# A change to a kernel

A Trainium2 kernel in Tile. Each change is traced through the code before it is run; then its result is given, and at the end why.

## The inputs

From the reference program:

~~~python
D_MODEL = 1024
BATCH = 1
SEQ = 512
DEPTH = 1
N_RET_HEADS = 8
RET_HEAD_DIM = D_MODEL // N_RET_HEADS
RET_WIDTH = N_RET_HEADS * RET_HEAD_DIM
RET_CHUNK = 128
ROPE_BASE = 10000.0
CONV_WIDTH = D_MODEL
CONV_GROUPS = 8
CONV_K = 3
FFN_HIDDEN = -(-8 * D_MODEL // (3 * 256)) * 256
EPS = 1e-6
N_MOD = 6
IN_SPLITS = [RET_WIDTH, RET_WIDTH, RET_WIDTH, RET_WIDTH,
             CONV_WIDTH, CONV_WIDTH, CONV_WIDTH,
             D_MODEL, D_MODEL]
IN_COLS = sum(IN_SPLITS)
kernel_name = "hybrid_retention_shortconv_block"
_drawn_inputs = setup_inputs
def setup_inputs(seed: int = 0) -> dict:
    key = jax.random.key(seed)
    ks = jax.random.split(key, 20)
    D = D_MODEL
    nrm = lambda k, shape, fan_in, s=1.0: s * jax.random.normal(k, shape, jnp.float32) * fan_in ** -0.5
    x = jax.random.normal(ks[0], (BATCH, SEQ, D), jnp.float32)
    c = jax.random.normal(ks[1], (BATCH, D), jnp.float32)
    positions = jnp.broadcast_to(jnp.arange(SEQ, dtype=jnp.int32)[None, :], (BATCH, SEQ))
    return {
        "x": x,
        "c": c,
        "positions": positions,
        "ada_w": nrm(ks[2], (DEPTH, D, N_MOD * D), D, 0.1),
        "ada_b": 0.02 * jax.random.normal(ks[3], (DEPTH, N_MOD * D), jnp.float32),
        "norm_mix_g": 1.0 + 0.02 * jax.random.normal(ks[4], (DEPTH, D), jnp.float32),
        "w_in": nrm(ks[5], (DEPTH, D, IN_COLS), D),
        "conv_w": nrm(ks[6], (DEPTH, CONV_K, CONV_WIDTH), CONV_K),
        "ret_w_out": nrm(ks[7], (DEPTH, RET_WIDTH, D), RET_WIDTH),
        "conv_w_out": nrm(ks[8], (DEPTH, CONV_WIDTH, D), CONV_WIDTH),
        "mix_w_out": nrm(ks[9], (DEPTH, D, D), D),
        "norm_ffn_g": 1.0 + 0.02 * jax.random.normal(ks[10], (DEPTH, D), jnp.float32),
        "ffn_w_gate": nrm(ks[11], (DEPTH, D, FFN_HIDDEN), D),
        "ffn_w_up": nrm(ks[12], (DEPTH, D, FFN_HIDDEN), D),
        "ffn_w_down": nrm(ks[13], (DEPTH, FFN_HIDDEN, D), FFN_HIDDEN),
        "final_norm_g": 1.0 + 0.02 * jax.random.normal(ks[14], (D,), jnp.float32),
    }
def setup_inputs(seed=0):
    import zlib
    import numpy as np
    out = dict(_drawn_inputs(seed))
    spreads = {}
    factors = {'ada_b': 3.287,
     'norm_mix_g': 8.0,
     'ret_w_out': 2.746,
     'norm_ffn_g': 64.0,
     'final_norm_g': 8.292}
    for name, (base, spread) in spreads.items():
        noise = np.random.default_rng([zlib.crc32(name.encode()), seed]).standard_normal(out[name].shape)
        drawn = base * np.exp(spread * noise) if base else spread * noise
        out[name] = __import__('jax').numpy.asarray(drawn.astype(out[name].dtype))
    for name, factor in factors.items():
        out[name] = (out[name] * factor).astype(out[name].dtype)
    return out
~~~

## The kernel

This version passes the check below.

~~~python
import math
from contextlib import ExitStack
import numpy as np
import concourse.bass as bass
import concourse.tile as tile
from concourse import mybir
from concourse.masks import make_identity
from concourse._compat import with_exitstack
F32 = mybir.dt.float32
F32R = mybir.dt.float32r
BF16 = mybir.dt.bfloat16
I32 = mybir.dt.int32
AF = mybir.ActivationFunctionType
ALU = mybir.AluOpType
AX = mybir.AxisListType
P = 128
S = 512
D = 1024
H = 8
KT = D // P
NT = S // P
FFN = 2816
NF = FFN // P
EPS = 1e-6
TWOPI = 2.0 * math.pi
MAGIC = 1.5 * 2.0**23
HALF = 0.4999999
COL = {n: i * D for i, n in enumerate(("q", "k", "v", "g", "b", "c", "u", "ga", "gb"))}
ADA = {n: i * D for i, n in enumerate(("sh_m", "sc_m", "gt_m", "sh_f", "sc_f", "gt_f"))}
def inv_two_pi_parts():
    from fractions import Fraction
    rest = Fraction("0.15915494309189533576888376337251436203445964574045644874766734405889679763")
    parts = []
    for _ in range(5):
        m, e = math.frexp(float(rest))
        p = math.ldexp(round(m * 4096), e - 12)
        parts.append(p)
        rest -= Fraction(p)
    return parts
class InTurn:
    def __init__(self, tc, engine):
        self.tc, self.engine, self.strict, self.last = tc, engine, False, None
    def __getattr__(self, name):
        op = getattr(self.engine, name)
        def run(*args, **kw):
            if self.strict and self.last is not None:
                with self.tc.issue_after(self.last.ins):
                    self.last = op(*args, **kw)
            else:
                self.last = op(*args, **kw)
            return self.last
        return run
@with_exitstack
def block_kernel(ctx, tc, x, c, positions, ada_w, ada_b, norm_mix_g, w_in, conv_w, ret_w_out,
                 conv_w_out, mix_w_out, norm_ffn_g, ffn_w_gate, ffn_w_up, ffn_w_down,
                 final_norm_g, inv_freq, decay, out):
    nc = tc.nc
    pe, vec, act, pool = (InTurn(tc, e) for e in (nc.tensor, nc.vector, nc.scalar, nc.gpsimd))
    mm, transpose = pe.matmul, pe.transpose
    cp = ctx.enter_context(tc.tile_pool(name="cp", bufs=1))
    hp = ctx.enter_context(tc.tile_pool(name="hp", bufs=1))
    wp = ctx.enter_context(tc.tile_pool(name="wp", bufs=4))
    tp = ctx.enter_context(tc.tile_pool(name="tp", bufs=32))
    sp = ctx.enter_context(tc.tile_pool(name="sp", bufs=4))
    ps = ctx.enter_context(tc.tile_pool(name="ps", bufs=4, space=bass.MemoryType.PSUM))
    def slot(name, dt=F32, shape=None):
        return tp.tile(shape or [P, S], dt, tag="slot", name=name)
    def scr(name, dt=F32, shape=None):
        return tp.tile(shape or [P, S], dt, tag="scr", bufs=12, name=name)
    def misc(name, dt=F32):
        return tp.tile([P, S], dt, tag="misc", bufs=6, name=name)
    def acc(name):
        return ps.tile([P, S], F32, tag="acc", bufs=4, name=name)
    def aux(name, shape=None):
        return ps.tile(shape or [P, S], F32, tag="aux", bufs=2, name=name)
    def pv(name):
        return ps.tile([P, S], F32, tag="pv", bufs=2, name=name)
    def load_raw(src, k0, nk, n0, nn, name):
        t = wp.tile([P, nk, nn], F32, tag="raw", bufs=3, name=name)
        with tc.issue_after(load_raw.last.ins):
            load_raw.last = nc.sync.dma_start(
                t, src[k0 * P:(k0 + nk) * P, n0:n0 + nn].rearrange("(k p) n -> p k n", p=P))
        return t
    def split(view, shape, name, eng=None):
        hi = wp.tile(shape, F32R, tag="hi", name=name + "_h")
        act.copy(hi, view)
        lo = wp.tile(shape, F32R, tag="lo", name=name + "_l")
        (eng or vec).tensor_tensor(lo, view, hi.bitcast(F32), ALU.subtract)
        return hi, lo
    def split_act(src, name, hi=None, lo=None, eng=None):
        hi = slot(name + "_h", F32R) if hi is None else hi
        lo = slot(name + "_l", F32R) if lo is None else lo
        act.copy(hi, src)
        (eng or vec).tensor_tensor(lo, src, hi.bitcast(F32), ALU.subtract)
        return hi, lo
    def mm3(o, wh, wl, xh, xl, first, last):
        mm(o, lhsT=wl, rhs=xh, start=first, stop=False)
        mm(o, lhsT=wh, rhs=xl, start=False, stop=False)
        mm(o, lhsT=wh, rhs=xh, start=False, stop=last)
    small = nc.gpsimd
    rows = cp.tile([P, P], F32, name="rows")
    vec.memset(rows, 0.0)
    R_ADA, R_GM, R_GF, R_CW = 0, 48, 56, 64
    small.dma_start(rows[0:48], ada_b.rearrange("o (r p) -> (o r) p", p=P))
    small.dma_start(rows[48:56], norm_mix_g.rearrange("o (r p) -> (o r) p", p=P))
    small.dma_start(rows[56:64], norm_ffn_g.rearrange("o (r p) -> (o r) p", p=P))
    small.dma_start(rows[64:88], conv_w.rearrange("o t (r p) -> (o t r) p", p=P))
    ident = cp.tile([P, P], F32, name="ident")
    make_identity(nc, ident)
    eps_t = cp.tile([P, 1], F32, name="eps_t")
    nc.gpsimd.memset(eps_t, EPS)
    ones32 = cp.tile([P, P], F32, name="ones32")
    nc.gpsimd.memset(ones32, 1.0)
    blk = cp.tile([P, P], F32, name="blk")
    nc.gpsimd.memset(blk, 0.0)
    nc.gpsimd.memset(blk[0:64, 0:64], 1.0)
    nc.gpsimd.memset(blk[64:128, 64:128], 1.0)
    HS = S // 2
    c_sb = cp.tile([P, KT], F32, name="c_sb")
    nc.sync.dma_start(c_sb, c.rearrange("o (p k) -> (o p) k", p=P))
    small = nc.gpsimd
    ivf = cp.tile([P, 1], F32, name="ivf")
    small.dma_start(ivf, inv_freq.rearrange("(f o) -> f o", o=1))
    posi = cp.tile([P, HS], I32, name="posi")
    for i in range(2):
        small.dma_start(posi[64 * i:64 * i + 64],
                        positions[0, HS * i:HS * (i + 1)].partition_broadcast(64))
    x2 = x[0].rearrange("(t p) (h n) -> t h p n", p=P, n=S)
    cs = cp.tile([P, KT], F32, name="cs")
    act.activation(cs, c_sb, AF.Silu)
    warm = cp.tile([P, 1], F32, name="warm")
    with tc.issue_after(act.last.ins):
        act.activation(warm, eps_t, AF.Sqrt)
    blkr = cp.tile([P, P], F32R, name="blkr")
    act.copy(blkr, blk)
    onesr = cp.tile([P, P], F32R, name="onesr")
    act.copy(onesr, ones32)
    vecs = []
    def rows_by_feature():
        tr = aux("tr_rows")
        transpose(tr[:, 0:P], rows, ident)
        vecs.append(cp.tile([P, P], F32, name="vecs"))
        act.copy(vecs[0], tr[:, 0:P])
    aw = ada_w[0].rearrange("(p k) n -> p k n", p=P)
    aw6 = ada_w[0].rearrange("(p k) (s n) -> p k s n", p=P, n=D)
    def ada_sum(pieces, n, name):
        a = sp.tile([P, n], F32, tag="adaacc", bufs=2, name=f"acc_{name}")
        for k, piece in enumerate(pieces):
            m = n // len(piece)
            for i, w in enumerate(piece):
                o = a[:, i * m:(i + 1) * m]
                if k == 0:
                    vec.tensor_scalar_mul(o, w, cs[:, 0:1])
                else:
                    vec.scalar_tensor_tensor(o, w, cs[:, k:k + 1], o, ALU.mult, ALU.add)
        return a
    mod = {}
    for f in ("m", "f"):
        mod["a_" + f] = cp.tile([P, KT], F32, name="a_" + f)
        mod["s_" + f] = cp.tile([P, KT], F32, name="s_" + f)
    ada_raw = {}
    ADA_PE = (0,)
    def ada_load(f, j, n):
        s0 = 0 if f == "m" else 3
        cols = slice(j * P, (j + n) * P)
        pieces = []
        if f == "m":
            raw = wp.tile([P, KT, 2, P], F32, tag="raw", bufs=3, name=f"ada_{f}{j}")
            for k in range(0, KT, 4):
                for i in range(2):
                    load_raw.last = nc.sync.dma_start(raw[:, k:k + 4, i],
                                                      aw6[:, k:k + 4, s0 + i, cols])
            pieces = [[raw[:, k].rearrange("p s n -> p (s n)")] for k in range(KT)]
        else:
            for k in range(0, KT, 4):
                raw = wp.tile([P, 4, 2, n * P], F32, tag="raw", bufs=3, name=f"ada_{f}{j}_{k}")
                for i in range(2):
                    load_raw.last = nc.sync.dma_start(raw[:, :, i], aw6[:, k:k + 4, s0 + i, cols])
                pieces += [[raw[:, q].rearrange("p s n -> p (s n)")] for q in range(4)]
        ada_raw[f, j] = pieces
    def mod_vecs(f, j, n):
        pieces = ada_raw.pop((f, j))
        pt = aux(f"mod_{f}{j}")
        if f == "m" and j in ADA_PE:
            for i in range(2):
                for k in range(KT):
                    mm(pt[:, i:i + 1], lhsT=pieces[k][0][:, i * P:(i + 1) * P], rhs=cs[:, k:k + 1],
                       start=k == 0, stop=k == KT - 1)
        else:
            a = ada_sum(pieces, 2 * n * P, f"{f}{j}")
            for i in range(2 * n):
                mm(pt[:, i:i + 1], lhsT=a[:, i * P:(i + 1) * P], rhs=ones32[:, 0:1],
                   start=True, stop=True)
        if not vecs:
            rows_by_feature()
        r0 = R_ADA + ADA["sc_" + f] // P + j
        r1 = R_ADA + ADA["sh_" + f] // P + j
        g0 = (R_GM if f == "m" else R_GF) + j
        av = mod["a_" + f][:, j:j + n]
        vec.tensor_tensor(av, pt[:, n:2 * n], vecs[0][:, r0:r0 + n], ALU.add)
        vec.scalar_tensor_tensor(av, av, 1.0, vecs[0][:, g0:g0 + n], ALU.add, ALU.mult)
        vec.tensor_tensor(mod["s_" + f][:, j:j + n], pt[:, 0:n], vecs[0][:, r1:r1 + n], ALU.add)
    def half_ss(part, s, h, name):
        junk = sp.tile([P, S], BF16, tag="junk", bufs=2, name=f"{name}_j{h}")
        act.activation(junk, part, AF.Square, accum_out=s[:, h:h + 1])
    def row_rstd(s, name):
        r = sp.tile([P, 1], F32, tag="rr", name=name + "_r")
        vec.tensor_tensor(r, s[:, 0:1], s[:, 1:2], ALU.add)
        act.activation(r, r, AF.Sqrt, scale=1.0 / D, bias=eps_t)
        vec.reciprocal(r, r)
        return r
    ang, angh, ah = misc("ang"), misc("angh", F32R), misc("ah")
    fr, fy, ft = misc("fr"), misc("fy"), misc("ft")
    ivp = inv_two_pi_parts()
    def to_frac(o, a, scale, n):
        pool.tensor_scalar(fy[:, 0:n], a, scale, MAGIC, ALU.mult, ALU.add)
        yield pool.tensor_scalar(fy[:, 0:n], fy[:, 0:n], 1.0, -MAGIC, ALU.mult, ALU.add)
        if scale != 1.0:
            pool.tensor_scalar(o, a, scale, 0.0, ALU.mult, ALU.add)
            a = o
        yield pool.tensor_tensor(o, a, fy[:, 0:n], ALU.subtract)
    def add_scaled(o, a, scale):
        pool.tensor_scalar(fy[:, 0:HS], a, scale, 0.0, ALU.mult, ALU.add)
        yield pool.tensor_tensor(o, o, fy[:, 0:HS], ALU.add)
    def rotary():
        pool.tensor_copy(ang[:, 0:HS], posi)
        yield pool.tensor_scalar(ang[:, 0:HS], ang[:, 0:HS], ivf, None, ALU.mult)
        act.copy(angh[:, 0:HS], ang[:, 0:HS])
        yield pool.tensor_copy(ah[:, 0:HS], angh[:, 0:HS].bitcast(F32))
        yield pool.tensor_tensor(ah[:, HS:S], ang[:, 0:HS], ah[:, 0:HS], ALU.subtract)
        f = fr[:, 0:HS]
        yield from to_frac(fr, ah, ivp[0], S)
        yield from to_frac(fr, fr, 1.0, S)
        yield from to_frac(ft, ah, ivp[1], S)
        yield pool.tensor_tensor(fr, fr, ft, ALU.add)
        yield from to_frac(ft[:, 0:HS], ah[:, 0:HS], ivp[2], HS)
        yield pool.tensor_tensor(f, f, ft[:, 0:HS], ALU.add)
        yield pool.tensor_tensor(f, f, fr[:, HS:S], ALU.add)
        yield from add_scaled(f, ah[:, HS:S], ivp[2])
        yield from add_scaled(f, ah[:, 0:HS], ivp[3])
        yield from add_scaled(f, ah[:, HS:S], ivp[3])
        yield from add_scaled(f, ah[:, 0:HS], ivp[4])
        yield from to_frac(f, f, 1.0, HS)
        yield pool.tensor_scalar(fr[:, HS:S], f, 1.0, 0.25, ALU.mult, ALU.add)
        yield from to_frac(fr[:, HS:S], fr[:, HS:S], 1.0, HS)
    rotary_steps = rotary()
    def rotary_on(n):
        for _ in range(n):
            if next(rotary_steps, None) is None:
                return
    wi = w_in[0]
    xs = [[None] * 2 for _ in range(NT)]
    w_raw = {}
    def x_load():
        for t in range(NT):
            xt = wp.tile([P, 2, S], F32, tag="hi", name=f"x_{t}")
            for h in range(2):
                xs[t][h] = xt[:, h]
                nc.sync.dma_start(xs[t][h], x2[t, h])
    def w_load(k):
        for n in "vkq":
            w_raw[n, k] = scr(f"w_{n}0_{k}", F32, [P, 2, 2 * P])
            load_raw.last = nc.sync.dma_start(
                w_raw[n, k], wi[k * P:(k + 2) * P, COL[n]:COL[n] + 2 * P].rearrange(
                    "(k p) n -> p k n", p=P))
    loads = [lambda: ada_load("m", 0, 1), x_load, lambda: w_load(0)]
    for k in range(1, KT):
        loads.append(lambda k=k: ada_load("m", k, 1))
        if k % 2 == 0:
            loads.append(lambda k=k: w_load(k))
    plan = [4, 6, 7, 9, 10, 12, 13, 13]
    pe.strict = pool.strict = True
    for fn in loads[:2]:
        fn()
    made = [2]
    ssq = sp.tile([P, NT, 2], F32, tag="ssq", bufs=1, name="ssq")
    r4 = sp.tile([P, NT], F32, tag="r4", bufs=1, name="r4")
    act.strict = vec.strict = True
    def x_squares(t):
        half_ss(xs[t][0], ssq[:, t], 0, f"n1_{t}")
        junk = sp.tile([P, S], BF16, tag="junk2", bufs=1, name=f"n1k_{t}")
        vec.scalar_tensor_tensor(junk, xs[t][1], 1.0, xs[t][1], ALU.mult, ALU.mult,
                                 accum_out=ssq[:, t, 1:2])
        vec.tensor_tensor(r4[:, t:t + 1], ssq[:, t, 0:1], ssq[:, t, 1:2], ALU.add)
    def x_sqrt(t):
        r = r4[:, t:t + 1]
        act.activation(r, r, AF.Sqrt, scale=1.0 / D, bias=eps_t)
    def x_scaled(t):
        r = r4[:, t:t + 1]
        vec.reciprocal(r, r)
        vec.tensor_scalar_mul(xs[t][0], xs[t][0], r)
    x_squares(0)
    x_squares(1)
    x_sqrt(0)
    x_scaled(0)
    x_squares(2)
    x_sqrt(1)
    x_scaled(1)
    x_squares(3)
    x_sqrt(2)
    x_sqrt(3)
    x_scaled(2)
    mod_vecs("m", 0, 1)
    x_scaled(3)
    rotary_on(1)
    Hh = hp.tile([P, KT, S], F32R, tag="Hh", name="Hh")
    Hl = hp.tile([P, KT, S], F32R, tag="Hl", name="Hl")
    grp = [("v", 0), ("v", 1), ("k", 0), ("k", 1), ("q", 0), ("q", 1)]
    gps = {}
    for i, g in enumerate(grp):
        gps[g] = acc(f"p_{g[0]}{g[1]}") if i < 4 else pv(f"p_{g[0]}{g[1]}")
    wt = {}
    hist = []
    PRE = (12, 4, 4, 4, 4, 4, 4, 4)
    W_POOL = [("q", 0)] + [(n, k) for k in (2, 4, 6) for n in "vkq"][:-2]
    ROT = (2, 3, 3, 3, 6, 7, 9)
    hlast = []
    def w_split(n, k):
        wt[n, k] = split_act(w_raw.pop((n, k)), "", slot(f"w_{n}0_{k}_h", F32R, [P, 2, 2 * P]),
                             slot(f"w_{n}0_{k}_l", F32R, [P, 2, 2 * P]),
                             pool if (n, k) in W_POOL else None)
    def ready(k):
        for fn in loads[made[0]:plan[k]]:
            fn()
        made[0] = max(made[0], plan[k])
        if k:
            mod_vecs("m", k, 1)
        if k == 0:
            for n in "vkq":
                w_split(n, k)
        tx = aux(f"tx_{k}")
        for t in range(NT):
            transpose(tx[:, t * P:(t + 1) * P],
                                xs[t][k // 4][:, (k % 4) * P:(k % 4 + 1) * P], ident)
        h32 = slot(f"h32_{k}")
        av, sv = mod["a_m"][:, k:k + 1], mod["s_m"][:, k:k + 1]
        act.activation(h32, tx, AF.Identity, scale=av, bias=sv)
        hist.append(act.copy(Hh[:, k, :], h32))
        hlast.append(vec.tensor_tensor(Hl[:, k, :], h32, Hh[:, k, :].bitcast(F32), ALU.subtract))
        if k % 2 and k + 1 < KT:
            for n in "vkq":
                w_split(n, k + 1)
    def products(k):
        ops = []
        for part in range(3):
            at = k == 0 and part == 0, k == KT - 1 and part == 2
            x = (Hl if part == 2 else Hh)[:, k, :]
            for n, i in grp:
                w = wt[n, k - k % 2][1 if part == 0 else 0][:, k % 2, :]
                if n == "v":
                    for t in range(2):
                        ts = slice((2 * i + t) * P, (2 * i + t + 1) * P)
                        ops.append((n, i, gps[n, i][:, 2 * t * P:2 * (t + 1) * P], x[:, ts], w,
                                    (at[0] and t == 0, at[1] and t == 1)))
                else:
                    ops.append((n, i, gps[n, i], w[:, i * P:(i + 1) * P], x, at))
        if k == KT - 1:
            ops.sort(key=lambda o: grp.index(o[:2]))
        return ops
    ready(0)
    act.strict = vec.strict = False
    with tc.issue_after(act.last.ins):
        rotary_on(2)
        for t in range(NT):
            act.mul(xs[t][1], xs[t][1], r4[:, t:t + 1])
    for k in range(KT):
        for i, (_, _, o, w, x, (first, last)) in enumerate(products(k)):
            if i == PRE[k] and k + 1 < KT:
                ready(k + 1)
                rotary_on(ROT[k])
            mm(o, lhsT=w, rhs=x, start=first, stop=last)
    rotary_on(100)
    pe.strict = pool.strict = False
    gate_w = {}
    def gate_split(p, i):
        if i == 0:
            gate_w[p] = load_raw(wi, 0, KT, COL["g"] + 2 * p * P, 2 * P, f"w_g{p}").rearrange(
                "p k (h e c) -> p k h e c", h=2, e=2)
        hi, lo = split(gate_w[p][:, :, :, i, :], [P, KT, 2, 64], f"w_g{p}{i}")
        gate_w[p, i] = [w.rearrange("p k h c -> p k (h c)") for w in (hi, lo)]
    with tc.issue_after(hist[-1].ins), tc.issue_after(hlast[-1].ins):
        for i in range(2):
            gate_split(0, i)
    with tc.issue_after(vec.last.ins):
        vec.tensor_scalar(fr, fr, HALF, -HALF, ALU.min, ALU.max)
    hist.append(act.last)
    later = []
    def after(n, fn):
        later.append([n, fn])
    def tick():
        due = [e for e in later if e[0] <= 1]
        later[:] = [[n - 1, fn] for n, fn in later if n > 1]
        for _, fn in due:
            fn()
    ropeC = cp.tile([P, S], F32, name="ropeC")
    ropeS = cp.tile([P, S], F32, name="ropeS")
    def rope_tables():
        for half in range(2):
            a0 = slice(half * 64, half * 64 + 64)
            for dup in range(2):
                o0 = slice(dup * 64, dup * 64 + 64)
                t0 = slice(half * HS, half * HS + HS)
                with tc.issue_after(hist[-1].ins):
                    act.activation(ropeC[o0, t0], fr[a0, HS:S], AF.Sin, scale=TWOPI)
                    act.activation(ropeS[o0, t0], fr[a0, 0:HS], AF.Sin,
                                   scale=TWOPI if dup == 0 else -TWOPI)
    def rope(pt, name):
        a = scr(name + "_a")
        b = scr(name + "_b")
        vec.tensor_tensor(a, pt, ropeC, ALU.mult)
        vec.tensor_tensor(b[0:64], pt[64:128], ropeS[64:128], ALU.mult)
        vec.tensor_tensor(b[64:128], pt[0:64], ropeS[0:64], ALU.mult)
        vec.tensor_tensor(a, a, b, ALU.add)
        return split_act(a, name)
    def value(pt, name, into, b):
        pt = pt.rearrange("p (q n) -> p q n", n=P)
        mean = sp.tile([P, NT], F32, tag="vm", name=name + "_m")
        vec.tensor_reduce(mean, pt, axis=AX.X, op=ALU.add)
        vec.tensor_scalar_mul(mean, mean, 1.0 / P)
        vc = scr(name + "_c", F32, [P, NT, P])
        vec.tensor_tensor(vc, pt, mean.unsqueeze(2).to_broadcast([P, NT, P]), ALU.subtract)
        into[b] = split_act(vc, name, slot(name + "_h", F32R, [P, NT, P]),
                            slot(name + "_l", F32R, [P, NT, P]))
    def value_proj(p, eng=None):
        raw = load_raw(wi, 0, KT, COL["v"] + 2 * p * P, 2 * P, f"w_v{p}")
        ws = [split(raw[:, 4 * s:4 * s + 4, :], [P, 4, 2 * P], f"w_v{p}{s}", eng) for s in range(2)]
        for b in range(2):
            pt = acc(f"p_v{p}{b}")
            for k in range(KT):
                wh, wl = (w[:, k % 4, :] for w in ws[k // 4])
                for t in range(2):
                    ts = slice((2 * b + t) * P, (2 * b + t + 1) * P)
                    o = pt[:, 2 * t * P:2 * (t + 1) * P]
                    mm(o, lhsT=Hl[:, k, ts], rhs=wh, start=k == 0 and t == 0, stop=False)
                    mm(o, lhsT=Hh[:, k, ts], rhs=wl, start=False, stop=False)
                    mm(o, lhsT=Hh[:, k, ts], rhs=wh, start=False, stop=k == KT - 1 and t == 1)
            yield b, pt
            tick()
    def fm_gemm(pt, wh, wl, Ah, Al, ts=slice(0, S)):
        for k in range(KT):
            xh, xl = (Ah[:, k, ts], Al[:, k, ts]) if Al is not None else Ah[k]
            kh, kl = (wh[k], wl[k]) if isinstance(wh, list) else (wh[:, k, :], wl[:, k, :])
            mm3(pt[:, ts], kh, kl, xh, xl, k == 0, k == KT - 1)
        return pt
    def proj(src, col, Ah, Al, name, eng=None):
        raw = load_raw(src, 0, KT, col, 2 * P, "w_" + name)
        for i in range(2):
            wh, wl = split(raw[:, :, i * P:(i + 1) * P], [P, KT, P], f"w_{name}{i}", eng)
            yield i, fm_gemm(acc(f"p_{name}{i}"), wh, wl, Ah, Al)
            tick()
    def gate_proj(p):
        for i in range(2):
            if p:
                gate_split(p, i)
            wh, wl = gate_w.pop((p, i))
            yield i, fm_gemm(acc(f"p_g{p}{i}"), wh, wl, Hh, Hl)
            tick()
    ret_in = [None] * H
    def retention(p, kk, qq, vv, gg):
        dec, ys, sm = {}, {}, {}
        yh = [scr(f"y{p}_{e}") for e in range(2)]
        sqs = {}
        def scores(u):
            i, j = divmod(u, NT)
            n = S - j * P
            if j == 0:
                dec[i] = misc(f"dec{2 * p + i}")
                with tc.issue_after(load_raw.last.ins):
                    nc.sync.dma_start(dec[i], decay[2 * p + i])
            st = aux(f"st{p}_{u}")
            mm3(st[:, 0:n], kk[i][0][:, j * P:(j + 1) * P], kk[i][1][:, j * P:(j + 1) * P],
                qq[i][0][:, j * P:], qq[i][1][:, j * P:], True, True)
            s32 = scr(f"sm{p}_{u}")
            vec.tensor_tensor(s32[:, 0:n], st[:, 0:n], dec[i][:, 0:n], ALU.mult)
            sh, sl = scr(f"sh{p}_{u}", F32R), scr(f"sl{p}_{u}", F32R)
            sm[u] = split_act(s32[:, 0:n], "", sh[:, 0:n], sl[:, 0:n])
        def values(u):
            i, j = divmod(u, NT)
            if j == 0:
                ys[i] = pv(f"y{p}{i}")
            vh, vl = (v[:, 2 * (j % 2) + i, :] for v in vv[j // 2])
            mm3(ys[i][:, j * P:], vh, vl, sm[u][0], sm[u][1], j == 0, j == NT - 1)
            if j == NT - 1:
                for e in range(2):
                    act.copy(yh[e][64 * i:64 * i + 64], ys[i][64 * e:64 * e + 64])
        def squares():
            sq = [scr(f"sq{p}{e}") for e in range(2)]
            for e in range(2):
                act.activation(sq[e], yh[e], AF.Square)
            vec.tensor_tensor(sq[0], sq[0], sq[1], ALU.add)
            sqs[0] = split_act(sq[0], "", scr(f"sq{p}_h", F32R), scr(f"sq{p}_l", F32R))
        rstd = [None]
        def variance():
            var = aux(f"var{p}")
            mm(var, lhsT=blkr, rhs=sqs[0][1], start=True, stop=False)
            mm(var, lhsT=blkr, rhs=sqs[0][0], start=False, stop=True)
            rstd[0] = scr(f"rstd{p}")
            act.activation(rstd[0], var, AF.Sqrt, scale=1.0 / P, bias=eps_t)
            vec.reciprocal(rstd[0], rstd[0])
            for e in range(2):
                yn = scr(f"yn{p}{e}")
                vec.tensor_tensor(yn, yh[e], gg[e], ALU.mult)
                vec.tensor_tensor(yn, yn, rstd[0], ALU.mult)
                ret_in[2 * p + e] = split_act(yn, f"ri{2 * p + e}")
        def step(u):
            if u < 8:
                scores(u)
            if u >= 1:
                values(u - 1)
        for u in range(9):
            after(2 + u, lambda u=u: step(u))
        after(11, squares)
        after(12, variance)
    for p in range(H // 2):
        kk, qq, vv, gg = {}, {}, {}, {}
        if p == 0:
            for i in range(2):
                value(gps["v", i], f"v{p}{i}", vv, i)
            rope_tables()
            for i in range(2):
                kk[i] = rope(gps["k", i], f"k{p}{i}")
            for i in range(2):
                qq[i] = rope(gps["q", i], f"q{p}{i}")
        else:
            for i, pt in value_proj(p, pool if p == 1 else None):
                value(pt, f"v{p}{i}", vv, i)
            for i, pt in proj(wi, COL["k"] + 2 * p * P, Hh, Hl, f"k{p}"):
                kk[i] = rope(pt, f"k{p}{i}")
            for i, pt in proj(wi, COL["q"] + 2 * p * P, Hh, Hl, f"q{p}"):
                qq[i] = rope(pt, f"q{p}{i}")
        retention(p, kk, qq, vv, gg)
        for i, pt in gate_proj(p):
            gg[i] = slot(f"g{p}{i}")
            act.activation(gg[i], pt, AF.Silu)
    conv_in = [None] * KT
    for p in range(KT // 2):
        cc, uu = {}, {}
        for i, pt in proj(wi, COL["c"] + 2 * p * P, Hh, Hl, f"c{p}"):
            cc[i] = scr(f"c{p}{i}")
            act.copy(cc[i], pt)
        for i, pt in proj(wi, COL["u"] + 2 * p * P, Hh, Hl, f"u{p}"):
            u = cc[i]
            vec.tensor_tensor(u, pt, cc[i], ALU.mult)
            f = 2 * p + i
            cw = [vecs[0][:, R_CW + 8 * t + f:R_CW + 8 * t + f + 1] for t in range(3)]
            cv = scr(f"cv{f}")
            vec.tensor_scalar_mul(cv, u, cw[2])
            vec.scalar_tensor_tensor(cv[:, 1:S], u[:, 0:S - 1], cw[1], cv[:, 1:S], ALU.mult,
                                     ALU.add)
            vec.scalar_tensor_tensor(cv[:, 2:S], u[:, 0:S - 2], cw[0], cv[:, 2:S], ALU.mult,
                                     ALU.add)
            uu[i] = cv
        for i, pt in proj(wi, COL["b"] + 2 * p * P, Hh, Hl, f"b{p}"):
            vec.tensor_tensor(uu[i], pt, uu[i], ALU.mult)
            conv_in[2 * p + i] = split_act(uu[i], f"ci{2 * p + i}")
    def ret_out(p):
        raw = wp.tile([P, KT, 2 * P], F32, tag="raw", bufs=3, name=f"w_ya{p}")
        src = ret_w_out[0, :, 2 * p * P:2 * (p + 1) * P].rearrange(
            "(q h e c) n -> h e c q n", h=2, e=2, c=64)
        dst = raw.rearrange("p (q e) n -> p e q n", e=2)
        for h in range(2):
            for e in range(2):
                load_raw.last = nc.sync.dma_start(dst[64 * h:64 * h + 64, e], src[h, e])
        for i in range(2):
            wh, wl = split(raw[:, :, i * P:(i + 1) * P], [P, KT, P], f"w_ya{p}{i}")
            yield i, fm_gemm(acc(f"p_ya{p}{i}"), wh, wl, ret_in, None)
            tick()
    m_a = [None] * KT
    merged = [None] * KT
    for p in range(KT // 2):
        sg = {}
        for i, pt in proj(wi, COL["ga"] + 2 * p * P, Hh, Hl, f"ga{p}"):
            sg[i] = scr(f"sga{p}{i}")
            act.activation(sg[i], pt, AF.Sigmoid)
        for i, pt in ret_out(p):
            vec.tensor_tensor(sg[i], pt, sg[i], ALU.mult)
            m_a[2 * p + i] = sg[i]
        ada_load("f", 2 * p, 2)
        mod_vecs("f", 2 * p, 2)
    gate = {}
    def gate_vec(name):
        gate[name] = [misc(f"{name}_{h}") for h in range(2)]
        for h in range(2):
            with tc.issue_after(load_raw.last.ins):
                nc.sync.dma_start(
                    gate[name][h],
                    ada_b[0, ADA[name] + h * S:ADA[name] + (h + 1) * S].partition_broadcast(P))
        for j in range(4):
            raw = wp.tile([P, KT, 2 * P], F32, tag="raw", bufs=3, name=f"ada_{name}{j}")
            col = ADA[name] + 2 * j * P
            load_raw.last = nc.sync.dma_start(raw, aw[:, :, col:col + 2 * P])
            a = ada_sum([[raw[:, k]] for k in range(KT)], 2 * P, f"{name}{j}")
            gh = sp.tile([P, 2 * P], F32R, tag="gh", bufs=1, name=f"gh_{name}{j}")
            gl = sp.tile([P, 2 * P], F32R, tag="gl", bufs=1, name=f"gl_{name}{j}")
            act.copy(gh, a)
            vec.tensor_tensor(gl, a, gh.bitcast(F32), ALU.subtract)
            pt = aux(f"gp_{name}{j}")
            mm(pt[:, 0:2 * P], lhsT=onesr, rhs=gl, start=True, stop=False)
            mm(pt[:, 0:2 * P], lhsT=onesr, rhs=gh, start=False, stop=True)
            gv = gate[name][j // 2][:, (j % 2) * 2 * P:(j % 2 + 1) * 2 * P]
            vec.tensor_tensor(gv, gv, pt[:, 0:2 * P], ALU.add)
    for p in range(KT // 2):
        sg = {}
        for i, pt in proj(wi, COL["gb"] + 2 * p * P, Hh, Hl, f"gb{p}"):
            sg[i] = scr(f"sgb{p}{i}")
            act.activation(sg[i], pt, AF.Sigmoid)
        for i, pt in proj(conv_w_out[0], 2 * p * P, conv_in, None, f"yb{p}"):
            f = 2 * p + i
            vec.tensor_tensor(sg[i], pt, sg[i], ALU.mult)
            vec.tensor_tensor(sg[i], sg[i], m_a[f], ALU.add)
            merged[f] = split_act(sg[i], f"mg{f}")
        if p == 1:
            gate_vec("gt_m")
    def tm_gemm(src, acts, k0, nk, h, groups, early, name):
        ws = []
        for kc in range(0, nk, 4):
            m = min(4, nk - kc)
            raw = load_raw(src, k0 + kc, m, h * S, S, f"w_{name}{h}_{kc}")
            for s in range(0, m, 2):
                ws.append(split(raw[:, s:s + 2, :], [P, 2, S], f"w_{name}{h}_{kc + s}"))
        def one(k, t):
            wh, wl = ws[k // 2][0][:, k % 2, :], ws[k // 2][1][:, k % 2, :]
            ah, al = acts[k]
            ts = slice(t * P, (t + 1) * P)
            mm(groups[t], lhsT=al[:, ts], rhs=wh, start=k == 0, stop=False)
            mm(groups[t], lhsT=ah[:, ts], rhs=wl, start=False, stop=False)
            mm(groups[t], lhsT=ah[:, ts], rhs=wh, start=False, stop=k == nk - 1)
        for k in range(early):
            for t in range(NT):
                one(k, t)
        for t in range(NT):
            for k in range(early, nk):
                one(k, t)
            yield t
    x1 = [[slot(f"x1_{t}_{h}") for h in range(2)] for t in range(NT)]
    with tc.issue_after(load_raw.last.ins):
        for t in range(NT):
            for h in range(2):
                nc.sync.dma_start(x1[t][h], x2[t, h])
    def add_gated(t, h, pt, g):
        d = scr(f"dx_{g}{t}{h}")
        vec.tensor_tensor(d, pt, gate[g][h], ALU.mult)
        vec.tensor_tensor(x1[t][h], x1[t][h], d, ALU.add)
    Gh = hp.tile([P, KT, S], F32R, tag="Hh", name="Gh")
    Gl = hp.tile([P, KT, S], F32R, tag="Hl", name="Gl")
    ss2 = [sp.tile([P, 2], F32, tag="ss", name=f"n2s_{t}") for t in range(NT)]
    def norm2(t):
        r = row_rstd(ss2[t], f"n2_{t}")
        xn = []
        for h in range(2):
            xn.append(scr(f"xn2_{t}{h}"))
            vec.tensor_scalar_mul(xn[h], x1[t][h], r)
        def rest():
            ts = slice(t * P, (t + 1) * P)
            for h in range(2):
                tx = aux(f"tx2_{t}{h}", [P, 4, P])
                for k in range(4):
                    nc.tensor.transpose(tx[:, k, :], xn[h][:, k * P:(k + 1) * P], ident)
                ks = slice(4 * h, 4 * h + 4)
                h32 = scr(f"h232_{t}{h}", F32, [P, 4, P])
                for k in range(4):
                    q = slice(4 * h + k, 4 * h + k + 1)
                    if k % 2:
                        act.activation(h32[:, k, :], tx[:, k, :], AF.Identity,
                                       scale=mod["a_f"][:, q], bias=mod["s_f"][:, q])
                    else:
                        vec.tensor_scalar(h32[:, k, :], tx[:, k, :], mod["a_f"][:, q],
                                          mod["s_f"][:, q], ALU.mult, ALU.add)
                act.copy(Gh[:, ks, ts], h32)
                vec.tensor_tensor(Gl[:, ks, ts], h32, Gh[:, ks, ts].bitcast(F32), ALU.subtract)
        after(1, rest)
    early_w = []
    raw = load_raw(ffn_w_gate[0], 0, KT, 0, 2 * P, "w_fg0")
    for i in range(2):
        wh, wl = [], []
        for k in range(0, KT, 4):
            h, l = split_act(raw[:, k:k + 4, i * P:(i + 1) * P], "",
                             slot(f"w_fg0{i}_{k}h", F32R, [P, 4, P]),
                             slot(f"w_fg0{i}_{k}l", F32R, [P, 4, P]))
            wh += [h[:, q, :] for q in range(4)]
            wl += [l[:, q, :] for q in range(4)]
        early_w.append((wh, wl))
    for h in range(2):
        groups = [acc(f"mix{h}_{t}") for t in range(NT)]
        for t in tm_gemm(mix_w_out[0], merged, 0, KT, h, groups, 4 if h == 0 else 0, "mix"):
            tick()
            add_gated(t, h, groups[t], "gt_m")
            half_ss(x1[t][h], ss2[t], h, f"n2_{t}")
            if h == 1:
                norm2(t)
    def first_ffn():
        ws, pts = list(early_w), [acc(f"p_fg0{i}") for i in range(2)]
        raw = load_raw(ffn_w_up[0], 0, KT, 0, 2 * P, "w_fu0")
        for i in range(2):
            ws.append(split(raw[:, :, i * P:(i + 1) * P], [P, KT, P], f"w_fu0{i}", pool))
            pts.append(acc(f"p_fu0{i}"))
        for half in range(2):
            for i in range(4):
                fm_gemm(pts[i], ws[i][0], ws[i][1], Gh, Gl, slice(half * HS, half * HS + HS))
                if half == 0 and i == 0:
                    tick()
                if half == 1 and i >= 2:
                    yield i - 2, pts[i - 2], pts[i]
    def swiglu(col):
        if col == 0:
            for i, pg, pu in first_ffn():
                g = scr(f"fg{col}_{i}")
                act.activation(g, pg, AF.Silu)
                vec.tensor_tensor(g, pu, g, ALU.mult)
                yield split_act(g, f"fa{i}")
            return
        gg = {}
        for i, pt in proj(ffn_w_gate[0], col, Gh, Gl, f"fg{col}"):
            gg[i] = scr(f"fg{col}_{i}")
            act.activation(gg[i], pt, AF.Silu)
        for i, pt in proj(ffn_w_up[0], col, Gh, Gl, f"fu{col}"):
            vec.tensor_tensor(gg[i], pt, gg[i], ALU.mult)
            yield split_act(gg[i], f"fa{col}_{i}")
    o2 = out[0].rearrange("(t p) (h n) -> t h p n", p=P, n=S)
    ss3 = [sp.tile([P, 2], F32, tag="ss", name=f"nfs_{t}") for t in range(NT)]
    PARTS = ((0, 12), (12, 10))
    for part, (f0, nf) in enumerate(PARTS):
        af = []
        for q in range(nf // 2):
            af += swiglu((f0 + 2 * q) * P)
        if part == 0:
            gate_vec("gt_f")
        for h in range(2):
            groups = [acc(f"dn{part}{h}_{t}") for t in range(NT)]
            if part == 1 and h == 0:
                fg = [misc(f"fg_{i}") for i in range(2)]
                for i in range(2):
                    with tc.issue_after(load_raw.last.ins):
                        nc.sync.dma_start(
                            fg[i], final_norm_g[i * S:(i + 1) * S].partition_broadcast(P))
            for t in tm_gemm(ffn_w_down[0], af, f0, nf, h, groups, nf - (6 if part and h else 4),
                             f"dn{part}"):
                add_gated(t, h, groups[t], "gt_f")
                if part == 1:
                    half_ss(x1[t][h], ss3[t], h, f"nf_{t}")
                    vec.tensor_tensor(x1[t][h], x1[t][h], fg[h], ALU.mult)
                if part == 1 and h == 1:
                    r = row_rstd(ss3[t], f"nf_{t}")
                    for i in range(2):
                        o = scr(f"o_{t}{i}")
                        if i:
                            vec.tensor_scalar_mul(o, x1[t][i], r)
                        else:
                            act.mul(o, x1[t][i], r)
                        nc.sync.dma_start(o2[t, i], o)
_INS = ["x", "c", "positions", "ada_w", "ada_b", "norm_mix_g", "w_in", "conv_w", "ret_w_out",
        "conv_w_out", "mix_w_out", "norm_ffn_g", "ffn_w_gate", "ffn_w_up", "ffn_w_down",
        "final_norm_g"]
def shape_constants():
    e = np.arange(0, P, 2, dtype=np.float32) / np.float32(P)
    inv_freq = np.float32(1) / np.power(10000.0, e.astype(np.float64)).astype(np.float32)
    lg = np.log(1.0 - 2.0 ** (-5.0 - np.arange(H))).astype(np.float32).astype(np.float64)
    rel = np.arange(S)[None, :] - np.arange(P)[:, None]
    dec = np.exp(lg[:, None, None] * np.maximum(rel, 0)[None]) * (rel >= 0)[None] * P**-0.5
    return np.tile(inv_freq, 2), dec.astype(np.float32)
def kernel(**inputs):
    import concourse.bacc as bacc
    from concourse.bass_utils import run_bass_kernel_spmd
    nc = bacc.Bacc("TRN2", target_bir_lowering=False, num_devices=1)
    arrays, args = {}, []
    given = {n: np.ascontiguousarray(inputs[n]) for n in _INS}
    given["inv_freq"], given["decay"] = shape_constants()
    for name, a in given.items():
        arrays[f"in_{name}_dram"] = a
        args.append(nc.dram_tensor(f"in_{name}_dram", a.shape, mybir.dt.from_np(a.dtype),
                                   kind="ExternalInput").ap())
    args.append(nc.dram_tensor("out_0_dram", (1, S, D), F32, kind="ExternalOutput").ap())
    with tile.TileContext(nc) as tc:
        block_kernel(tc, *args)
    r = run_bass_kernel_spmd(nc, [arrays], core_ids=[0])
    return r.results[0]["out_0_dram"]
~~~

## The check

Each version is built for the chip and then run in the instruction-level simulator with its race detector on. The run must end, and the outputs must be finite and agree with the reference within bounds. A version can fail by a data race, a semaphore race, a deadlock, NaN or inf, wrong values, a read of memory that it has not written, or a refusal by the build. The simulator fills memory that was never written with NaN and refuses most reads of bytes that still belong to an earlier tile. Tile gives a tile its slot at its first write; tiles of one tag take their slots in the order in which the code first writes them, while other ready work may be reordered; a deadlock over slots is found when the kernel is built. The race detector takes semaphore waits and drains, with what follows from them, as order. Queue order serves between TensorE's matmuls and transposes, except in the row-tile case below; on another engine it does not order a compute instruction's write after an earlier compute instruction's read, whatever the distance. It also counts as data races, when nothing orders them, two engines on one PSUM bank and 32-partition quadrant, reads included; two matmuls from different row tiles of one tiling mode into one bank and quadrant; and two Pool instructions in which different Q7 cores both read or both write the same 16 partitions, the cores being counted from each operand's start partition. A wait on an engine's compute instruction covers its earlier compute instructions. Most reads of SBUF or PSUM bytes last written under another tensor's name are refused, padding included.

## Change 1, to the kernel above

~~~diff
--- before.py
+++ after.py
@@ -202,7 +202,7 @@
         vec.tensor_tensor(mod["s_" + f][:, j:j + n], pt[:, 0:n], vecs[0][:, r1:r1 + n], ALU.add)
     def half_ss(part, s, h, name):
         junk = sp.tile([P, S], BF16, tag="junk", bufs=2, name=f"{name}_j{h}")
-        act.activation(junk, part, AF.Square, accum_out=s[:, h:h + 1])
+        act.activation(junk[:, 0:part.shape[-1]], part, AF.Square, accum_out=s[:, h:h + 1])
     def row_rstd(s, name):
         r = sp.tile([P, 1], F32, tag="rr", name=name + "_r")
         vec.tensor_tensor(r, s[:, 0:1], s[:, 1:2], ALU.add)
@@ -496,11 +496,10 @@
             mm(var, lhsT=blkr, rhs=sqs[0][0], start=False, stop=True)
             rstd[0] = scr(f"rstd{p}")
             act.activation(rstd[0], var, AF.Sqrt, scale=1.0 / P, bias=eps_t)
-            vec.reciprocal(rstd[0], rstd[0])
             for e in range(2):
                 yn = scr(f"yn{p}{e}")
                 vec.tensor_tensor(yn, yh[e], gg[e], ALU.mult)
-                vec.tensor_tensor(yn, yn, rstd[0], ALU.mult)
+                pool.tensor_tensor(yn, yn, rstd[0], ALU.divide)
                 ret_in[2 * p + e] = split_act(yn, f"ri{2 * p + e}")
         def step(u):
             if u < 8:
@@ -611,36 +610,41 @@
             merged[f] = split_act(sg[i], f"mg{f}")
         if p == 1:
             gate_vec("gt_m")
-    def tm_gemm(src, acts, k0, nk, h, groups, early, name):
+    def tm_gemm(src, acts, k0, nk, h, groups, early, name, cut=False):
         ws = []
         for kc in range(0, nk, 4):
             m = min(4, nk - kc)
             raw = load_raw(src, k0 + kc, m, h * S, S, f"w_{name}{h}_{kc}")
             for s in range(0, m, 2):
                 ws.append(split(raw[:, s:s + 2, :], [P, 2, S], f"w_{name}{h}_{kc + s}"))
-        def one(k, t):
-            wh, wl = ws[k // 2][0][:, k % 2, :], ws[k // 2][1][:, k % 2, :]
+        parts = [(t, slice(0, S)) for t in range(NT)]
+        if cut:
+            parts[-1:] = [(NT - 1, slice(i * HS, (i + 1) * HS)) for i in range(2)]
+        def one(k, i):
+            t, cs = parts[i]
+            wh, wl = ws[k // 2][0][:, k % 2, cs], ws[k // 2][1][:, k % 2, cs]
             ah, al = acts[k]
             ts = slice(t * P, (t + 1) * P)
-            mm(groups[t], lhsT=al[:, ts], rhs=wh, start=k == 0, stop=False)
-            mm(groups[t], lhsT=ah[:, ts], rhs=wl, start=False, stop=False)
-            mm(groups[t], lhsT=ah[:, ts], rhs=wh, start=False, stop=k == nk - 1)
+            o = groups[i][:, cs]
+            mm(o, lhsT=al[:, ts], rhs=wh, start=k == 0, stop=False)
+            mm(o, lhsT=ah[:, ts], rhs=wl, start=False, stop=False)
+            mm(o, lhsT=ah[:, ts], rhs=wh, start=False, stop=k == nk - 1)
         for k in range(early):
-            for t in range(NT):
-                one(k, t)
-        for t in range(NT):
+            for i in range(len(parts)):
+                one(k, i)
+        for i, part in enumerate(parts):
             for k in range(early, nk):
-                one(k, t)
-            yield t
+                one(k, i)
+            yield part if cut else part[0]
     x1 = [[slot(f"x1_{t}_{h}") for h in range(2)] for t in range(NT)]
     with tc.issue_after(load_raw.last.ins):
         for t in range(NT):
             for h in range(2):
                 nc.sync.dma_start(x1[t][h], x2[t, h])
-    def add_gated(t, h, pt, g):
-        d = scr(f"dx_{g}{t}{h}")
-        vec.tensor_tensor(d, pt, gate[g][h], ALU.mult)
-        vec.tensor_tensor(x1[t][h], x1[t][h], d, ALU.add)
+    def add_gated(t, h, pt, g, cs=slice(0, S)):
+        d = scr(f"dx_{g}{t}{h}_{cs.start}")[:, cs]
+        vec.tensor_tensor(d, pt[:, cs], gate[g][h][:, cs], ALU.mult)
+        vec.tensor_tensor(x1[t][h][:, cs], x1[t][h][:, cs], d, ALU.add)
     Gh = hp.tile([P, KT, S], F32R, tag="Hh", name="Gh")
     Gl = hp.tile([P, KT, S], F32R, tag="Hl", name="Gl")
     ss2 = [sp.tile([P, 2], F32, tag="ss", name=f"n2s_{t}") for t in range(NT)]
@@ -717,7 +721,7 @@
             vec.tensor_tensor(gg[i], pt, gg[i], ALU.mult)
             yield split_act(gg[i], f"fa{col}_{i}")
     o2 = out[0].rearrange("(t p) (h n) -> t h p n", p=P, n=S)
-    ss3 = [sp.tile([P, 2], F32, tag="ss", name=f"nfs_{t}") for t in range(NT)]
+    ss3 = [sp.tile([P, 3], F32, tag="ss3", name=f"nfs_{t}") for t in range(NT)]
     PARTS = ((0, 12), (12, 10))
     for part, (f0, nf) in enumerate(PARTS):
         af = []
@@ -733,21 +737,33 @@
                     with tc.issue_after(load_raw.last.ins):
                         nc.sync.dma_start(
                             fg[i], final_norm_g[i * S:(i + 1) * S].partition_broadcast(P))
-            for t in tm_gemm(ffn_w_down[0], af, f0, nf, h, groups, nf - (6 if part and h else 4),
-                             f"dn{part}"):
-                add_gated(t, h, groups[t], "gt_f")
-                if part == 1:
-                    half_ss(x1[t][h], ss3[t], h, f"nf_{t}")
-                    vec.tensor_tensor(x1[t][h], x1[t][h], fg[h], ALU.mult)
-                if part == 1 and h == 1:
-                    r = row_rstd(ss3[t], f"nf_{t}")
-                    for i in range(2):
-                        o = scr(f"o_{t}{i}")
-                        if i:
-                            vec.tensor_scalar_mul(o, x1[t][i], r)
-                        else:
-                            act.mul(o, x1[t][i], r)
-                        nc.sync.dma_start(o2[t, i], o)
+            if part == 0 or h == 0:
+                for t in tm_gemm(ffn_w_down[0], af, f0, nf, h, groups, nf - 4, f"dn{part}"):
+                    add_gated(t, h, groups[t], "gt_f")
+                    if part == 1:
+                        half_ss(x1[t][h], ss3[t], h, f"nf_{t}")
+                        vec.tensor_tensor(x1[t][h], x1[t][h], fg[h], ALU.mult)
+                continue
+            groups.append(aux("dn_last"))
+            xg = {}
+            for t, cs in tm_gemm(ffn_w_down[0], af, f0, nf, h, groups, nf - 6, f"dn{part}", True):
+                add_gated(t, h, groups[NT if cs.start else t], "gt_f", cs)
+                half_ss(x1[t][h][:, cs], ss3[t], 1 + cs.start // HS, f"nf_{t}")
+                if cs.start == 0:
+                    xg[t] = scr(f"xg_{t}")
+                else:
+                    vec.tensor_tensor(ss3[t][:, 1:2], ss3[t][:, 0:1], ss3[t][:, 1:2], ALU.add)
+                vec.tensor_tensor(xg[t][:, cs], x1[t][h][:, cs], fg[h][:, cs], ALU.mult)
+                if cs.stop < S:
+                    continue
+                r = row_rstd(ss3[t][:, cs.start // HS:], f"nf_{t}")
+                for i in (1, 0):
+                    o = scr(f"o_{t}{i}")
+                    if i:
+                        vec.tensor_scalar_mul(o, xg[t], r)
+                    else:
+                        act.mul(o, x1[t][0], r)
+                    nc.sync.dma_start(o2[t, i], o)
 _INS = ["x", "c", "positions", "ada_w", "ada_b", "norm_mix_g", "w_in", "conv_w", "ret_w_out",
         "conv_w_out", "mix_w_out", "norm_ffn_g", "ffn_w_gate", "ffn_w_up", "ffn_w_down",
         "final_norm_g"]
~~~

### Trace

1. The hunks, in order.
 - `half_ss`: the Square output becomes `junk[:, 0:part.shape[-1]]`, tag "junk", 2 bufs.
 - `variance`: `vec.reciprocal` on `rstd[0]` goes, and the second product becomes `pool.tensor_tensor(yn, yn, rstd[0], ALU.divide)`.
 - `tm_gemm`: gains `cut`, a list `parts`, outputs `groups[i][:, cs]`, and yields `part` or `part[0]`.
 - `add_gated`: gains `cs`, and slices `d`, `pt`, the gate and x1.
 - `ss3`: [P,3] under its own tag "ss3".
 - Final loop: the h=1 pass of part 1 is separate, with an extra `aux("dn_last")`, `xg` tiles from "scr", partial sums in columns 1 and 2, and outputs in the order 1, 0.

2. `half_ss`. All older callers pass 512 columns, so `junk[:, 0:512]` is the old access. The new callers pass 512 or 256, and input and output widths are equal. Nothing reads junk. Closed.

3. `variance`, operands. `rstd[0]` is `scr`, SBUF, F32, written by `act.activation(rstd[0], var, AF.Sqrt, ...)`. `yn` is `scr`, written by `vec.tensor_tensor(yn, yh[e], gg[e], ALU.mult)`. The Pool op therefore has no PSUM operand; `var` itself is read only by ScalarE. Value: before, yn * (1/r); now, yn / r. With r = sqrt(var/128 + 1e-6) > 0 no infinity arises, and the difference is rounding. Is divide legal on Pool for a tensor_tensor? The Trainium skill does not list the elementwise operators of GpSimd one by one; it describes the elementwise path as fp32 software code on the cores. This stays a small residual risk.

4. `variance`, ordering. Pool waits for the VectorE product and for the ScalarE root through tile dependencies. Then `split_act` has `act.copy(hi, src)` and a vec subtraction reading yn, both depending on Pool's write. Do the two divides (e=0, e=1) conflict between cores? Both start at partition 0 over 128 partitions, so core k takes 16k to 16k+15 in each; no different core touches the same group. The neighbours on Pool at that time for p=0 are the `value_proj(1, pool)` subtractions, also full height. `pool.strict` is False by then, so no forced order is added. Slot order of "scr" is still rstd, yn0, yn1. rstd is now released by Pool rather than VectorE, and that Pool op needs no later scr tile. No cycle.

5. `tm_gemm` without cut. `parts` = (0..3, 0:512); `one(k, i)` has t = i and `groups[i][:, 0:512]`. It yields `part[0]` = t. For the mix calls, part 0 and part 1 h=0, instructions are as before. The early count was nf-4 there and remains so: 8 for nf=12 and 6 for nf=10.

6. `tm_gemm` with cut, nf=10, early=4. `parts[-1:]` is replaced, giving i=0..2 full, i=3 → (3, 0:256), i=4 → (3, 256:512). `groups` has five entries, since `groups.append(aux("dn_last"))` precedes the call. For i=4: weights `ws[k // 2][0][:, k % 2, 256:512]`, stationary `al[:, 384:512]`, output `groups[4][:, 256:512]`, 128x256 on both sides. The k=0 start clears the bits of a whole 2 KiB bank. Could it hit the other half's open group? The halves are in different tiles, acc number 3 and dn_last, so in different banks. Each group has one start at k=0 and then 29 accumulating matmuls.

7. PSUM slots and weight slots. Banks: acc 4 + aux 2 + pv 2 = 8; dn_last takes an existing aux slot. Earlier aux users end with `gate_vec("gt_f")`, whose readers do not depend on this stage. Weights: five hi/lo pairs on 4 slots each. The fifth pair needs pair 0 (k=0,1) released; the early rounds k=0..3 over all five parts finish every use of pairs 0 and 1. The late rounds for i=0 need k=4..9, thus pairs 2, 3, 4. The fifth takes the slot freed by pair 0. No deadlock. Raw: three tiles on three slots, each freed after its splits.

8. `add_gated`. For t=0..3 with start 0: `groups[t]`; for start 256: `groups[NT]` = groups[4]. It reads 0:256 of groups[3] and 256:512 of groups[4], precisely the written columns. `d` is written and read only in `cs`. TensorE may still fill dn_last while VectorE reads acc 3; different banks, so no collision.

9. Sums. Column 0 is written in the h=0 pass. For t<3, column 1 gets the full h=1 sum and `row_rstd(ss3[t][:, 0:])` adds columns 0 and 1. For t=3, column 1 gets the first half, then column 2 the second; col1 = col0 + col1, and `ss3[3][:, 1:]` adds columns 1 and 2. Is the sum folded twice? The `else` runs only for start 256, once. Column 2 is left unwritten for t<3 and not read there. ss3 has four tiles on four slots, live together.

10. `xg`. t<3: written whole. t=3: 0:256 in the first trip, then `continue`; 256:512 in the second; then read whole. `x1[t][1]` stays unscaled while Square reads it; `x1[t][0]` was multiplied by `fg[0]` at h=0. So both outputs carry x1*fg*r. scr order for t=3 is dx, xg, dx, o, o; only xg is held, against 12 slots. o2[t,1] takes xg, o2[t,0] takes x1[t][0]; the indices match.

11. Name `cs`. The loop `for t, cs in ...` rebinds the enclosing function's `cs`, the Silu tile, which `ada_sum` and `mod_vecs` read as a closure. Is either called afterwards? `gate_vec("gt_f")` runs in part 0, and the rebinding happens only in part 1, h=1, the last trip. `one`'s own `cs` is local. Harmless.

12. Space, bytes per partition.
 - tp: 50 x 2048 = 102400.
 - wp: 3 x 8192 + 8 x 4096 = 57344.
 - hp: 32768.
 - cp: 8704 + 288 = 8992.
 - sp: 9216 + 448 = 9664, and ss3 adds 4 x 32 = 128.
 Total 211296, under about 208 KiB.

13. Weighing. No certain fault appears. The riskiest new accesses are the Pool divide, closed for memory by `rstd[0] = scr(...)` and for order by tile dependencies, and the split last group, closed by `groups.append(aux("dn_last"))`. The remaining doubt is Pool's acceptance of divide. The forecast is that the version meets the check.

Verdict before the run: it passes the check (chance of passing: 83 in 100).

### Result

The version was refused by the build.

~~~text
AssertionError: tensor_tensor on nc.gpsimd: divide with in0 dt.float32, in1 dt.float32 and out dt.float32 has no Pool-engine datapath: with a floating-point out the Pool engine runs only pow, or add, subtract and mult on floating-point inputs (neuron-cc: NCC_IBIR766 "the Pool engine only supports pow/add/subtract/mult for float TensorTensor", or NCC_IXCG966 / NCC_IXCG083 when in0 is a 32- or 64-bit integer); use nc.vector.tensor_tensor
  line 438, in value_proj: tick()
  line 394, in tick: fn()
  line 502, in variance: pool.tensor_tensor(yn, yn, rstd[0], ALU.divide)
  line 50, in run: self.last = op(*args, **kw)
~~~

## Trying a fix

The message refuses a Pool `tensor_tensor` with `ALU.divide`: with a float32 output that engine runs only pow, add, subtract and mult. `yn` and `rstd[0]` are both F32 `scr` tiles. Change 1 wrote `pool.tensor_tensor(yn, yn, rstd[0], ALU.divide)` where a VectorE product stood, and dropped the reciprocal. `retention` queues `variance` with `after(12, variance)`; counting two ticks per generator, the p=0 call runs at the second tick of `value_proj(2)`, hence `tick()` in the message. Step 3 asked this question but left it as a small risk. The repair must run the division on an engine that accepts it, and the message names `nc.vector.tensor_tensor`. A Pool mult would need the removed reciprocal again. No other `ALU.divide` is printed; the other Pool `tensor_tensor` calls only add or subtract.

~~~diff
--- before.py
+++ after.py
@@ -500,5 +500,5 @@
                 yn = scr(f"yn{p}{e}")
                 vec.tensor_tensor(yn, yh[e], gg[e], ALU.mult)
-                pool.tensor_tensor(yn, yn, rstd[0], ALU.divide)
+                vec.tensor_tensor(yn, yn, rstd[0], ALU.divide)
                 ret_in[2 * p + e] = split_act(yn, f"ri{2 * p + e}")
         def step(u):
~~~

VectorE is the engine the message recommends, and `yn / rstd[0]` still equals the old product with the reciprocal up to rounding. Both inputs start at partition 0 in SBUF, and no tile or byte is added. The slot order of `scr` in `variance` stays as in the passing kernel. What remains is VectorE's own acceptance of divide, and a second fault in the split last pass, which the build had not reached when it stopped; the trace found none there. Chance of passing: 86 in 100.

The patched version was refused by the build.

~~~text
DOES NOT COMPILE: (TensorTensor: I-1487)Source Kernel "kernel:"File "kernel.py",line 50 [INTERNAL_ERROR] [NCC_IXCG966] Instruction engine check failed (DVE)
 6# 0x000055FC704DE59B in bin/walrus_driver
[cut]
~~~

### A second try, on top of the first

The first try cured Pool's refusal, but its patch fell short: it moved the division to VectorE. Building the instructions now ended, and the compiler refused one with `NCC_IXCG966`, "Instruction engine check failed (DVE)", on a TensorTensor, I-1487. Line 50 is only the wrapper's `self.last = op(*args, **kw)`, and the rest is cut, so the operator is not named. It is likely the divide: the patched `vec.tensor_tensor(yn, yn, rstd[0], ALU.divide)` is the only VectorE tensor_tensor whose operator is neither add, subtract nor mult. Neither engine takes this division, so the repair must supply 1/r and multiply. `vec.reciprocal(rstd[0], rstd[0])` did that in the passing kernel. The product goes back to Pool, where the change put it, because the first message lists mult among Pool's float operators.

~~~diff
--- before.py
+++ after.py
@@ -497,8 +497,9 @@
             rstd[0] = scr(f"rstd{p}")
             act.activation(rstd[0], var, AF.Sqrt, scale=1.0 / P, bias=eps_t)
+            vec.reciprocal(rstd[0], rstd[0])
             for e in range(2):
                 yn = scr(f"yn{p}{e}")
                 vec.tensor_tensor(yn, yh[e], gg[e], ALU.mult)
-                vec.tensor_tensor(yn, yn, rstd[0], ALU.divide)
+                pool.tensor_tensor(yn, yn, rstd[0], ALU.mult)
                 ret_in[2 * p + e] = split_act(yn, f"ri{2 * p + e}")
         def step(u):
~~~

No divide is left, and the values return to those of the passing kernel: product times reciprocal in fp32. Pool waits for VectorE's reciprocal and product through tile dependencies, both operands are SBUF tiles over 128 partitions, and no slot or byte is added. The remaining risk is that I-1487 was another instruction, or that the split last pass hides a race or a wrong sum. Chance of passing: 90 in 100.

The patched version passed the check.

The pass confirms the lines around the product in `variance`; the patched version was not run on a chip. The patch cures the fault and adds no order beyond the data's. It gives up dropping `vec.reciprocal` and keeps the product on Pool. No other printed place divides. The first try's "must run the division on an engine that accepts it" is false: reciprocal and mult suffice.

## Why change 1 failed

Two rules decide the two refusals, the first that of change 1 and the second that of the first try, and both come from the build. Pool has no datapath for a float32 `tensor_tensor` divide, which the builder asserts while the instruction is being created. On VectorE the same operation gets past the builder, but the compiler's engine check then refuses a TensorTensor. Its message names no operator. That it was the divide is borne out by the last run: the divide was replaced by a reciprocal and a product, and the refusal went away.

So the builder's advice to use `nc.vector.tensor_tensor` did not make divide available there. A float32 quotient of two tensors can be written as a reciprocal followed by a product. Before the change, `vec.reciprocal(rstd[0], rstd[0])` and a VectorE `ALU.mult` did just that, so neither rule was ever met. The product may stand on Pool, since mult is among its float operators.

On a chip. The build refuses this version, so no program exists and nothing reaches a chip.

The trace in hindsight. Step 3 asked the right question about `ALU.divide` on Pool but left it as "a small residual risk", and step 13 forecast a pass with that question open. Memory, dtype and ordering were checked, while the operator was not settled. The printed kernel gave a hint: its Pool `tensor_tensor` calls use only `ALU.add` and `ALU.subtract`, and its Pool `tensor_scalar` calls only mult and add. No VectorE `tensor_tensor` in it divides either. That does not prove a rule, but it shows that no passing line supported divide on either engine. The first try followed the builder's suggestion, named VectorE's acceptance of divide as a remaining risk, and met the second refusal.

Step 4 is also wrong about the neighbours. It placed the p = 0 divides beside the Pool subtractions of `value_proj(1, pool)`, which are all written between ticks 2 and 3. Tick 12 lies in `value_proj(2)`, whose `eng` is None.

Recounted, the 211296 bytes of step 12, the 29 accumulating matmuls of step 6 and the slot argument of step 7 hold. The patched version passed with the split last group in place.

To carry over. When an elementwise operation changes its engine or its operator, check that exact operator with its input and output dtypes against what the builder and the compiler accept on that engine. Here a float32 `tensor_tensor` with `ALU.divide` is refused on Pool by the builder and on VectorE by the compiler, while a VectorE reciprocal followed by a mult on Pool is accepted.
